# A change to a kernel

A Trainium2 kernel in Tile for eight cores. Each change is traced through the code before it is run; then its result is given, and at the end why.

## The inputs

From the reference program:

~~~python
D_MODEL = 1024
BATCH = 1
SEQ = 512
DEPTH = 2
D_MIX = D_MODEL
D_CONV = D_MIX // 2
CONV_WIDTH = 31
CONV_PAD = CONV_WIDTH // 2
HEAD_DIM = 64
N_Q_HEADS = (D_MIX - D_CONV) // HEAD_DIM
N_KV_HEADS = 2
GQA_GROUP = N_Q_HEADS // N_KV_HEADS
D_ATTN = N_Q_HEADS * HEAD_DIM
D_KV = N_KV_HEADS * HEAD_DIM
D_IN = 2 * D_CONV + D_ATTN + 2 * D_KV
WINDOW = 128
BLOCK = 128
D_FF = 2816
EPS = 1e-6
kernel_name = "hybrid_conformer_conv_swa_alibi_macaron"
_drawn_inputs = setup_float32
def setup_float32(seed: int = 0) -> dict:
    key = jax.random.key(0)
    ks = jax.random.split(key, 24)
    f32 = jnp.float32
    def nrm(k, shape, scale):
        return jax.random.normal(k, shape, f32) * scale
    def gain(k, shape):
        return 1.0 + 0.02 * jax.random.normal(k, shape, f32)
    return {
        "x": jax.random.normal(ks[0], (BATCH, SEQ, D_MODEL), f32),
        "ffn1_norm": gain(ks[1], (DEPTH, D_MODEL)),
        "ffn1_w_gate": nrm(ks[2], (DEPTH, D_MODEL, D_FF), D_MODEL ** -0.5),
        "ffn1_w_up": nrm(ks[3], (DEPTH, D_MODEL, D_FF), D_MODEL ** -0.5),
        "ffn1_w_down": nrm(ks[4], (DEPTH, D_FF, D_MODEL), D_FF ** -0.5),
        "mix_norm": gain(ks[5], (DEPTH, D_MODEL)),
        "w_in": nrm(ks[6], (DEPTH, D_MODEL, D_IN), D_MODEL ** -0.5),
        "conv_w": nrm(ks[7], (DEPTH, CONV_WIDTH, D_CONV), CONV_WIDTH ** -0.5),
        "conv_b": nrm(ks[8], (DEPTH, D_CONV), 0.01),
        "conv_ln_g": gain(ks[9], (DEPTH, D_CONV)),
        "conv_ln_b": nrm(ks[10], (DEPTH, D_CONV), 0.01),
        "attn_sink": nrm(ks[11], (DEPTH, N_Q_HEADS), 0.5),
        "out_norm_conv": gain(ks[12], (DEPTH, D_CONV)),
        "out_norm_attn": gain(ks[13], (DEPTH, D_ATTN)),
        "w_out": nrm(ks[14], (DEPTH, D_MIX, D_MODEL), D_MIX ** -0.5),
        "ffn2_norm": gain(ks[15], (DEPTH, D_MODEL)),
        "ffn2_w_gate": nrm(ks[16], (DEPTH, D_MODEL, D_FF), D_MODEL ** -0.5),
        "ffn2_w_up": nrm(ks[17], (DEPTH, D_MODEL, D_FF), D_MODEL ** -0.5),
        "ffn2_w_down": nrm(ks[18], (DEPTH, D_FF, D_MODEL), D_FF ** -0.5),
        "final_norm": gain(ks[19], (D_MODEL,)),
    }
def setup_float32(seed=0):
    import zlib
    import numpy as np
    out = dict(_drawn_inputs(seed))
    spreads = {}
    factors = {'ffn1_norm': 4.496,
     'conv_b': 3.895,
     'conv_ln_g': 12.707,
     'conv_ln_b': 27.69,
     'out_norm_conv': 18.704,
     'out_norm_attn': 16.702,
     'ffn2_norm': 7.03,
     'final_norm': 8.002}
    for name, (base, spread) in spreads.items():
        noise = np.random.default_rng([zlib.crc32(name.encode()), seed]).standard_normal(out[name].shape)
        drawn = base * np.exp(spread * noise) if base else spread * noise
        out[name] = __import__('jax').numpy.asarray(drawn.astype(out[name].dtype))
    for name, factor in factors.items():
        out[name] = (out[name] * factor).astype(out[name].dtype)
    return out
def setup_inputs():
    return {k: jnp.asarray(v).astype(jnp.bfloat16) for k, v in setup_float32(0).items()}
~~~

## The kernel

This version passes the check below. Parts that the changes do not touch are left out, as marked.

~~~python
import concourse.bass as bass
from concourse import mybir
BF = mybir.dt.bfloat16
F32 = mybir.dt.float32
I32 = mybir.dt.int32
ALU = mybir.AluOpType
ACTF = mybir.ActivationFunctionType
AX = mybir.AxisListType
D = 1024
SEQ = 512
NL = 2
C = 128
NC = 4
FF = 352
MT = [(0, 128), (128, 128), (256, 96)]
EPS = 1e-6
ALL = ("core_a", "core_b", "hbm")
def input_shard_spec():
    return {
        "ffn1_w_gate": (None, None, ALL),
        "ffn1_w_up": (None, None, ALL),
        "ffn1_w_down": (None, ALL, None),
# ... lines 23 to 37 left out
    def __init__(self):
        self.t = None
class Plan:
    def __init__(self):
        self.free = {}
        self.dma = 0.0
        self.recent = []
        self.begin = 1.6
        self.units = list(range(8))
        self.live = []
        self.now = 0.0
        self.seq = 0
    def find(self, k):
        return self.units[0] if self.units else None
    def grab(self, k):
        return self.units.pop(0)
    def give(self, key):
        self.units.append(key)
    def spawn(self, gen, prio, t=None):
        self.seq += 1
        item = [self.now if t is None else t, prio, self.seq, gen, None, None]
        self.live.append(item)
        self.step(item)
    def step(self, item, value=None):
        keep = self.now
        self.now = item[0]
        try:
            item[4] = item[3].send(value)
        except StopIteration:
            self.live.remove(item)
        self.now = keep
# ... lines 69 to 83 left out
    def keep_warm(self, t):
        f = self.free.get("PE", self.begin)
        n = int((t - f - 0.15) / FILL)
        if n <= 0 or not self.units:
            return
        for _ in range(n):
            self.filler(self.units[0])
        self.recent.append((f, f + n * FILL))
    def run(self):
        while self.live:
            best = None
            for item in self.live:
                t = self.start(item)
                if t is None:
                    continue
                key = (t if item[4][0] == "E" else t - 1e-3, item[1], item[2])
                if best is None or key < best[0]:
                    best = (key, item, t)
            assert best is not None, [i[4] for i in self.live]
            t0 = best[2]
            pick = best
            for item in self.live:
                t = self.start(item)
                if t is not None and item[4][0] == "E" and best[1][4][0] == "E" and item[4][1] == best[1][4][1] and t <= t0 + 0.1:
                    key = (item[1], t, item[2])
                    if key < (pick[1][1], pick[2], pick[1][2]):
                        pick = (None, item, t)
            item, t = pick[1], pick[2]
            value = None
            kind, a, b = item[4]
            if kind == "E" and a == "PE":
                self.keep_warm(t)
                busy = sum(min(y, t) - max(x, t - 3.4) for x, y in self.recent if y > t - 3.4)
                if busy < 1.25:
                    b = b * 1.55
                self.recent = [r for r in self.recent if r[1] > t - 3.4] + [(t, t + b)]
            if kind == "E":
                self.free[a] = t + b
                item[0] = t + b
                item[5] = a
            elif kind == "A":
                value = self.grab(a)
                item[0] = t
                item[5] = None
            else:
                item[0] = t
                if kind == "W":
                    item[5] = None
            self.step(item, value)
def PE(us):
    return ("E", "PE", us)
def DV(cols, k=0.00104):
    return ("E", "V", 0.065 + cols * k)
def AC(cols):
    return ("E", "A", 0.09 + cols * 0.00084)
def PL(cols):
    return ("E", "P", 0.36 + cols * 0.15)
def wait(ev):
    return ("W", ev, None)
def take(res):
    return ("A", res, None)
MM = 0.068
FILL = 0.22
PRIO = {k: 10 + i for i, k in enumerate(("1_0_01", "1_0_2", "1_0_3", "2_0_0", "2_0_1", "1_1_01", "2_0_23", "1_1_2", "1_1_3",
                                         "2_1_0", "2_1_1", "2_1_2", "2_1_3"))}
BUFS = {"hT": 3, "rb": 4, "gsc": 3, "fth": 3, "guq": 3, "cv": 3, "mx": 3, "pbx": 2}
ALIAS = {"srow": "row", "lnrow": "row", "ssr": "row", "sq0": "of", "junk": "of"}
SIZE = {"row": 2048, "of": 2048, "pbx": 4096, "hT": 1536, "gsc": 2048, "rr": 2048, "t1": 2048, "t2": 1024, "xsend": 512,
        "sq": 512, "xsf": 512}
class Kernel:
    def __init__(self, tc, ins, outs, pool, work, psum):
        self.tc, self.nc, self.ins, self.out = tc, tc.nc, ins, outs[0]
        self.pool, self.work, self.psum = pool, work, psum
        self.sem_i = 0
        self.loads = []
        self.held = []
        self.banks = [psum.tile([128, 512], F32, name=f"bank{i}", tag=f"bank{i}", bufs=1) for i in range(8)]
        self.plan = Plan()
        self.plan.filler = self.filler
    def rsq(self, t):
        self.nc.gpsimd.tensor_tensor(t, t, self.mhalf[:t.shape[0], :].to_broadcast(list(t.shape)), ALU.pow)
    def filler(self, key):
        self.nc.tensor.matmul(self.banks[key][:, 0:384], self.warm[:, 0:128], self.warm[:], start=True, stop=True)
    def P(self, shape, dt, name):
        return self.pool.tile(shape, dt, name=name)
    def W(self, shape, dt, tag, bufs=None):
# ... lines 170 to 177 left out
        t = self.work.tile([128, full // size], dt, name=name, tag=tag, bufs=bufs or BUFS.get(tag, 2))
# ... lines 179 to 183 left out
        return t
    def pget(self, shape, dt):
        n = 1
        for d in shape[1:]:
            n *= d
        size = n * (2 if dt == BF else 4)
        key = yield ("A", None, None)
        t = self.banks[key][:, 0:(size + 3) // 4]
        t = t[:shape[0]]
        if dt == BF:
            t = t.bitcast(BF)
        if len(shape) == 3:
            t = t.rearrange("p (a b) -> p a b", a=shape[1])
        self.held.append((t, key))
        return t
    def drop(self, t):
        for i, (o, key) in enumerate(self.held):
            if o is t:
                del self.held[i]
                self.plan.give(key)
                return
        raise KeyError
    def send(self, out_ap, in_ap, dur, ev=None, **kw):
        yield ("E", "P", 0.05)
        s = self.cc.sems[self.sem_i]
        self.sem_i += 1
        inc = self.cc.remote_dma_broadcast_einops(out_ap, in_ap, remote_sem=s, **kw)
        self.cc.wait_inc(s, inc, acquire=[out_ap])
        p = self.plan
        p.dma = max(p.dma, p.now + 0.5) + dur
        if ev is not None:
            ev.t = p.dma + 0.3
    def load(self, out, in_):
        i = self.nc.sync.dma_start(out=out, in_=in_)
        if len(self.loads) >= self.lag:
            self.tc.add_manual_dep(i.ins, self.loads[-self.lag].ins.name, mybir.DependencyInfo(mybir.DependencyClass.Sync, mybir.DependencyReason.DATA), reason="pace")
        self.loads.append(i)
    def load_ffn(self, l, n, first=False):
        nc, ins = self.nc, self.ins
# ... lines 223 to 247 left out
    def load_mix(self, l):
        nc, ins, pid = self.nc, self.ins, self.pid
        if l == 0:
            win = self.P([128, 8, 320], BF, f"win_{l}")
            wo = self.P([128, 8, 128], BF, f"wo_{l}")
        else:
            win, wo = self.wm[0]
        w = ins["w_in"][l].rearrange("(k p) c -> p k c", p=128)
        kv = self.kv
        offs = [pid * 64, pid * 64 + 512, pid * 64 + 1024, kv * 64 + 1536, kv * 64 + 1664]
        for i, o in enumerate(offs):
            self.load(win[:, :, i * 64:(i + 1) * 64], w[:, :, bass.ds(o, 64)])
        v = ins["w_out"][l].rearrange("(a r p) c -> a p r c", a=2, p=64)
        self.load(wo[0:64], v[0])
        self.load(wo[64:128], v[1])
        return win, wo
    def setup(self):
        nc, ins, pid = self.nc, self.ins, self.pid
        self.warm = self.P([128, 384], BF, "warm")
        nc.vector.memset(self.warm[:], 0.0)
        self.identf = self.P([128, 128], F32, "identf")
        di = self.P([128, 128], I32, "identi")
        nc.gpsimd.iota(di[:], pattern=[[-1, 128]], base=0, channel_multiplier=1)
        nc.vector.tensor_scalar(self.identf[:], di[:], 0, None, ALU.is_equal)
        self.ident = self.P([128, 128], BF, "ident")
        nc.vector.tensor_copy(self.ident[:], self.identf[:])
        self.ident4 = self.P([128, 128], BF, "ident4")
        nc.vector.tensor_scalar(self.ident4[:], self.identf[:], 4.0, None, ALU.mult)
        self.mhalf = self.P([128, 1], F32, "mhalf")
        nc.vector.memset(self.mhalf[:], -0.5)
# ... lines 278 to 283 left out
        self.onesh = self.P([9, 64], F32, "onesh")
        nc.vector.memset(self.onesh[:], 1.0 / 512)
        self.ysel = self.P([17, 2, 128], F32, "ysel")
        alt = self.W([17, 2], I32, "alt", 1)
        nc.gpsimd.iota(alt[:], pattern=[[1, 2]], base=0, channel_multiplier=1)
        row = self.W([17, 2], I32, "rowi", 1)
        nc.gpsimd.iota(row[:], pattern=[[0, 2]], base=0, channel_multiplier=1)
        alt2 = self.W([17, 2], I32, "alt2", 1)
        nc.vector.tensor_scalar(alt2[:], alt[:], 1, None, ALU.bitwise_and)
        alt3 = self.W([17, 2], F32, "alt3", 1)
        nc.vector.tensor_copy(alt3[:], alt2[:])
        low = self.W([17, 2], F32, "low", 1)
        nc.vector.tensor_scalar(low[:], row[:], 16, -1.0 / 512, ALU.is_lt, ALU.mult)
        nc.vector.tensor_mul(alt3[:], alt3[:], low[:])
        nc.vector.tensor_scalar(self.ysel[:], alt3[:].unsqueeze(2).to_broadcast([17, 2, 128]), 1.0 / 512, None, ALU.add)
        self.sel2b = self.P([128, 2], BF, "sel2b")
        nc.vector.memset(self.sel2b[:], 0.0)
        nc.vector.memset(self.sel2b[0:64, 0:1], 1.0)
        nc.vector.memset(self.sel2b[64:128, 1:2], 1.0)
        self.sel16 = self.P([128, 16], BF, "sel16")
        with nc.allow_low_precision("selector of ones and zeros"):
            nc.vector.tensor_reduce(self.sel16[:], self.identf[:].rearrange("q (r p) -> q p r", p=16), AX.X, ALU.add)
        self.stack = self.P([128, 64], F32, "stack")
        nc.vector.tensor_add(self.stack[:], self.identf[:, 0:64], self.identf[:, 64:128])
        self.h2 = self.P([128, 544], BF, "h2")
        nc.vector.memset(self.h2[:], 0.0)
        self.par = self.P([16, 128], BF, "par")
        nc.vector.memset(self.par[:], 0.0)
        self.cw = self.P([16, NL, 2, 64], BF, "cw")
        nc.vector.memset(self.cw[:], 0.0)
    def load_params(self):
        nc, ins, pid = self.nc, self.ins, self.pid
        par = self.par
        for i, (src, lo, n) in enumerate(((ins["mix_norm"], 0, 128), (ins["ffn2_norm"], 0, 128),
                                          (ins["ffn1_norm"][:, bass.ds(pid * 128, 128)], 0, 128), (ins["conv_b"], 0, 64),
                                          (ins["conv_ln_g"], 0, 64), (ins["conv_ln_b"], 0, 64),
                                          (ins["out_norm_conv"], 0, 64), (ins["out_norm_attn"], 64, 64))):
            nc.sync.dma_start(out=par[2 * i:2 * i + 2, lo:lo + n], in_=src[:, :])
        nc.sync.dma_start(out=self.cw[:, :, 0, :], in_=ins["conv_w"][:, 0:16].rearrange("l i c -> i l c"))
        nc.sync.dma_start(out=self.cw[0:15, :, 1, :], in_=ins["conv_w"][:, 16:31].rearrange("l i c -> i l c"))
        self.skb = self.P([128, 2], BF, "skb")
        nc.sync.dma_start(out=self.skb[:], in_=ins["attn_sink"].rearrange("l o -> (o l)").partition_broadcast(128))
        self.gfin = self.P([128, D], BF, "gfin")
    def setup2(self):
        nc, pid = self.nc, self.pid
        yield ("E", "P", 2.6)
        nc.gpsimd.memset(self.stA[:], D * EPS)
        nc.gpsimd.memset(self.stB[:], D * EPS)
        nc.gpsimd.memset(self.lnst[:, 0, :], 0.0)
        nc.gpsimd.memset(self.lnst[:, 1, :], 512 * EPS)
        nc.gpsimd.memset(self.yst[:], 512 * EPS)
        spare = self.spare
        di = spare[:, 0:768].bitcast(I32)
        yield ("E", "P", 0.5)
        nc.gpsimd.iota(di, pattern=[[-1, 384]], base=128, channel_multiplier=1)
        df = spare[:, 768:1536].bitcast(F32)
        yield DV(384)
        nc.vector.tensor_copy(df, di)
        ab = spare[:, 1536:2304].bitcast(F32)
        yield DV(384)
        nc.vector.scalar_tensor_tensor(ab, df, -1.0, df, ALU.mult, ALU.max)
        sl8 = self.P([128, 8], F32, "sl8")
        yield DV(64)
        for h in range(8):
            nc.vector.memset(sl8[:, h:h + 1], -(2.0 ** (-(h + 1))))
        slope = self.P([128, 1], F32, "slope")
        yield DV(384)
        nc.vector.tensor_copy(slope[:], sl8[:, bass.ds(pid, 1)])
        yield DV(384)
        nc.vector.tensor_scalar(df, ab, 128.5, -1e30, ALU.is_gt, ALU.mult)
        self.bias = self.P([128, 384], BF, "bias")
        yield DV(384)
        nc.vector.scalar_tensor_tensor(self.bias[:], ab, slope[:], df, ALU.mult, ALU.add)
        self.cd = []
        pars = self.P([128, 16], F32, "pars")
        p = (yield from self.pget([128, 16], BF))
        yield PE(0.1)
        nc.tensor.transpose(p, self.par[:], self.ident[0:16, 0:16])
        yield DV(16)
        nc.vector.tensor_copy(pars[:], p)
        yield DV(4)
        nc.vector.tensor_scalar(pars[:, 8:12], pars[:, 8:12], 0.5, None, ALU.mult)
        self.drop(p)
        self.g_mix, self.g_f2, self.g_f1, self.cb, self.lng, self.lnb, self.onc, self.ona = [pars[:, 2 * i:2 * i + 2] for i in range(8)]
        self.sink = self.P([128, 2], F32, "sink")
        yield DV(2)
        nc.vector.tensor_copy(self.sink[:], self.skb[:])
        for l in range(NL):
            pt = (yield from self.pget([128, 16], BF))
            yield PE(0.1)
            nc.tensor.transpose(pt, self.cw[:, l].rearrange("i a c -> i (a c)"), self.ident[0:16, 0:16])
            wt = self.P([128, 16], F32, f"cwt{l}")
            yield DV(16)
            nc.vector.tensor_scalar(wt[:], pt, 0.5, None, ALU.mult)
            self.drop(pt)
            cd = self.P([128, 16, 64], BF, f"cd{l}")
            yield ("E", "P", 1.9)
            nc.gpsimd.tensor_tensor(cd[:], self.stack[:].unsqueeze(1).to_broadcast([128, 16, 64]),
                                    wt[:].unsqueeze(2).to_broadcast([128, 16, 64]), ALU.mult)
            self.cd.append(cd)
    def rms_col(self, p, n, tag):
        v = self.W([128, n], F32, f"{tag}{n}", 4)
        yield DV(n)
        self.nc.vector.tensor_copy(v, p)
        self.drop(p)
        yield PL(n)
        self.rsq(v)
        return v
    def bcast(self, out, y, n=128):
        self.nc.tensor.matmul(out, y.to_broadcast([128, n]), self.identf[:], start=True, stop=True)
    def rms(self, st, g, ev, out, cols):
        nc = self.nc
        t0, n = g
        k = n // C
        yield wait(ev)
        out[3].t = self.plan.now
        p = (yield from self.pget([128, k], F32))
        yield PE(0.15 * k)
        for i in range(k):
            nc.tensor.matmul(p[:, i:i + 1], st[:, t0 + i * C:t0 + (i + 1) * C], self.onesd[:, 0:1], start=True, stop=True)
        y = (yield from self.rms_col(p, k, "rm"))
        out[1] = y
        out[4].t = self.plan.now
        b = (yield from self.pget([128, n], F32))
        yield PE(0.25 * k)
        for i in range(k):
            self.bcast(b[:, i * C:(i + 1) * C], y[:, i:i + 1])
        rb = self.W([128, n], F32, "rb")
        yield AC(n)
        nc.scalar.copy(rb, b)
        self.drop(b)
        out[0] = rb
        out[2].t = self.plan.now
    def rms_task(self, st, g, ev, prio, cols=False):
        out = [None, None, Event(), Event(), Event()]
        self.plan.spawn(self.rms(st, g, ev, out, cols), prio)
        return out
    def start_loads(self):
        nc, ins, pid = self.nc, self.ins, self.pid
        x = ins["x"][0]
        g8 = self.P([8, 128], BF, "g8")
# ... lines 425 to 427 left out
        xt = [wd[:, 0, :], wd[:, 1, :], wd[:, 2, :], wg[:].rearrange("p a b -> p (a b)")[:, 0:D]]
        def lx(t, eng):
            eng.dma_start(out=xt[t], in_=x[t * 128:(t + 1) * 128])
        def lp(i, eng):
            eng.dma_start(out=parts[i][0], in_=parts[i][1])
# ... lines 433 to 444 left out
        xo = self.spare[:, 2304:2816].rearrange("p (t f) -> p t f", t=NC)
        nc.sync.dma_start(out=xo, in_=x[:, bass.ds(pid * 128, 128)].rearrange("(t p) f -> p t f", p=128))
        return xt, g8, xo, w
    def start_x(self, t, xt, ev):
        nc = self.nc
        yield wait(ev)
        if t == 0:
            p = (yield from self.pget([128, 8], BF))
            yield PE(0.1)
            nc.tensor.transpose(p, self.g8[:], self.ident[0:8, 0:8])
            self.g8c = self.P([128, 8], F32, "g8c")
            yield DV(8)
            nc.vector.tensor_copy(self.g8c[:], p)
            self.drop(p)
            self.ss = self.P([128, NC], F32, "ss")
        sq = self.W([128, D], BF, "sq0", 2)
        yield AC(1024)
        nc.scalar.activation(sq, xt[t], ACTF.Square, scale=1.0 / 32, accum_out=self.ss[:, t:t + 1])
        p = (yield from self.pget([128, 8, 128], BF))
        yield PE(0.8)
        for k in range(8):
            nc.tensor.transpose(p[:, k, :], xt[t][:, k * 128:(k + 1) * 128], self.ident[:])
        yield DV(1024)
        nc.vector.tensor_tensor(self.xgS[t // 2][:, :, (t % 2) * C:(t % 2) * C + C], p[:],
                                self.g8c[:].unsqueeze(2).to_broadcast([128, 8, 128]), ALU.mult)
        self.drop(p)
    def start_r(self, t0, k, out):
        nc = self.nc
        v = self.W([128, k], F32, f"ss1{k}", 2)
        yield DV(k)
        nc.vector.tensor_scalar(v, self.ss[:, t0:t0 + k], EPS, None, ALU.add)
        yield PL(k)
        self.rsq(v)
        b = (yield from self.pget([128, k * C], F32))
        yield PE(0.25 * k)
        for i in range(k):
            nc.tensor.matmul(b[:, i * C:(i + 1) * C], v[:, i:i + 1].to_broadcast([128, 128]), self.identf[:], start=True, stop=True)
        rb = self.W([128, k * C], F32, "rb")
        yield AC(k * C)
        nc.scalar.copy(rb, b)
        self.drop(b)
        out[0] = rb
    def pr(self, bufs, g):
        t0, n = g
        return bufs[t0 // 256][:, :, t0 % 256:t0 % 256 + n]
    def evict(self, p, hT, m, M, n, rb, ev, left, done):
        nc = self.nc
        yield wait(ev)
        gs = self.W([128, 2, n], F32, "gsc")
        yield DV(2 * n)
        rb = rb[0]
        nc.vector.tensor_tensor(gs[:M], p[:M], rb[:M].unsqueeze(1).to_broadcast([M, 2, n]), ALU.mult)
        self.drop(p)
        th = self.W([128, n], F32, "fth")
        yield AC(n)
# ... lines 500 to 503 left out
        yield DV(n)
        nc.vector.scalar_tensor_tensor(hT[:M, m, :], th[:M], 1.0, q[:M], ALU.add, ALU.mult)
        left.append(m)
        if len(left) == 3:
            done.t = self.plan.now
    def ffn(self, w, xgs, g, ready, rout, pe, k_outer, prio, arrive, last):
        nc = self.nc
        wg, wu, wd = w
        n = g[1]
        yield wait(ready)
        yield wait(pe)
        xg = self.pr(xgs, g)
        hT = self.W([128, 3, n], BF, "hT")
        left, done = [], Event()
        if k_outer:
            ps = []
            for _ in MT:
                ps.append((yield from self.pget([128, 2, n], F32)))
            for k in range(8):
                yield PE(6 * MM * n / 128)
                for m, (o, M) in enumerate(MT):
                    for j, ww in enumerate((wg, wu)):
                        nc.tensor.matmul(ps[m][:M, j, :], ww[:, k, o:o + M], xg[:, k, :], start=k == 0 and j == 0, stop=k == 7,
                                         skip_group_check=True)
            for m, (o, M) in enumerate(MT):
                self.plan.spawn(self.evict(ps[m], hT, m, M, n, rout, rout[2], left, done), prio)
        else:
            for m, (o, M) in enumerate(MT):
                p = (yield from self.pget([128, 2, n], F32))
                for j, ww in enumerate((wg, wu)):
                    yield PE(8 * MM * n / 128)
                    for k in range(8):
                        nc.tensor.matmul(p[:M, j, :], ww[:, k, o:o + M], xg[:, k, :], start=k == 0, stop=k == 7)
                self.plan.spawn(self.evict(p, hT, m, M, n, rout, rout[2], left, done), prio)
        if xgs is self.xgS and g[0] == 3 * C:
            self.w2[0] = self.load_ffn(0, 2)
        self.pe_turn()
        yield wait(done)
        if last:
            yield from self.last_down(wd, hT, g, arrive)
# ... lines 544 to 546 left out
        state = []
        out = Event()
        def ev(oo, p):
            if oo % 2 == 0 or n == 256:
                yield AC(512)
                nc.scalar.copy(pb[:, per * oo:per * oo + per, :], p[:])
            else:
                yield DV(256)
                nc.vector.tensor_copy(pb[:, 4:6, :], p[:, 0:2])
                yield AC(256)
                nc.scalar.copy(pb[:, 6:8, :], p[:, 2:4])
            self.drop(p)
            state.append(oo)
            if len(state) == 8 // per:
                out.t = self.plan.now
        for oo in range(8 // per):
            p = (yield from self.pget([128, per, n], F32))
            for i in range(per):
                o = per * oo + i
                yield PE(3 * MM * n / 128)
                for m, (_, M) in enumerate(MT):
                    nc.tensor.matmul(p[:, i, :], wd[:M, m, o * 128:(o + 1) * 128], hT[:M, m, :], start=m == 0, stop=m == 2)
            self.plan.spawn(ev(oo, p), prio)
        yield wait(out)
        yield from self.send(self.pr(self.R, g), pb, 0.73 * n / 128, arrive, rearrange="R p S f -> S p R f")
    def pe_turn(self):
        self.turn.t = self.plan.now
    def reduce(self, g, ev):
        nc = self.nc
        t0, n = g
        yield wait(ev)
        R, x = self.pr(self.R, g), self.x[:, t0:t0 + n]
        t1 = self.W([128, 4, n], BF, "t1")
# ... lines 580 to 587 left out
        yield DV(n)
        nc.vector.scalar_tensor_tensor(x, t3, 0.25, x, ALU.mult, ALU.add)
    def gather(self, g, gain, l, xgs, st, ev, evs, prio):
        nc = self.nc
# ... lines 592 to 595 left out
        def stat():
            yield AC(n)
            nc.scalar.activation(sq, x, ACTF.Square)
            p = (yield from self.pget([1, n], F32))
            yield PE(MM * n / 128 + 0.05)
            nc.tensor.matmul(p, self.ones[:], sq, start=True, stop=True)
            sr = self.W([1, n], F32, "srow")
            yield AC(n)
            nc.scalar.copy(sr, p)
            self.drop(p)
            yield from self.send(st[0:8, t0:t0 + n], sr, 0.03, evs, repeat="R p f -> S (R p) f")
        yield AC(n)
        nc.scalar.activation(xs, x, ACTF.Copy, scale=gain[:, l:l + 1])
        self.plan.spawn(stat(), prio)
        yield from self.send(self.pr(xgs, g), xs, 0.73 * n / 128, ev, repeat="R p f -> S p R f")
    def win(self, l, g, ev, rout, done, prio):
        nc = self.nc
        t0, n = g
        k2 = n // C
        yield wait(ev)
        yield wait(rout[3])
        win, xg = self.wm[l][0], self.pr(self.xgA, g)
        sl = slice(t0, t0 + n)
# ... lines 619 to 625 left out
        for i in range(k2):
            for k in range(8):
                nc.tensor.matmul(v[:, i, :], xg[:, k, i * C:(i + 1) * C], win[:, k, 256:320], start=k == 0, stop=k == 7)
        yield wait(rout[2])
        rb = rout[0]
        gt = self.W([64, n], F32, "gt")
# ... lines 632 to 642 left out
        self.drop(p)
        yield wait(rout[4])
        y = rout[1]
        for i in range(k2):
# ... lines 647 to 650 left out
    def win_gate(self, l, g, gt, ar, done, prio):
        nc = self.nc
        t0, n = g
        yield AC(n)
        nc.scalar.activation(gt, gt, ACTF.Tanh, scale=0.5)
        z = 1 if t0 == 0 else 0
        yield ("E", "V", 0.02)
        yield DV(n)
        nc.vector.scalar_tensor_tensor(self.h2[0:64, 15 + t0:15 + t0 + n], gt, 1.0, ar, ALU.add, ALU.mult)
        yield DV(n)
        nc.vector.scalar_tensor_tensor(self.h2[64:128, t0 - 1 + z:t0 - 1 + n], gt[:, z:], 1.0, ar[:, z:], ALU.add, ALU.mult)
        done[0].t = self.plan.now
    def conv(self, l, g, ev, arrive):
        nc = self.nc
        t0, n = g
        yield wait(ev)
        p = (yield from self.pget([64, n], F32))
        cd = self.cd[l]
# ... lines 669 to 689 left out
    def attn(self, l, b, yt, ysq, off, ev, done):
# ... lines 691 to 693 left out
        bo = (lo - (b - 1)) * C
        yield wait(ev)
        s = (yield from self.pget([128, 384], F32))
        yield PE(2 * MM * n / 128)
# ... lines 698 to 735 left out
        yield AC(C)
        nc.scalar.activation(yt[64:128, off:off + C], po[64:128], ACTF.Copy, scale=self.ona[64:128, l:l + 1])
        yield AC(C)
        nc.scalar.activation(ysq[64:128, off:off + C], po[64:128], ACTF.Square)
        self.drop(po)
        done.t = self.plan.now
    def conv2(self, l, g, yt, ysq, ev, attn_done, arrY, arrS, prio):
        nc = self.nc
        t0, n = g
        k = n // C
        st = self.lnst
        yield wait(ev)
        q = (yield from self.pget([128, 2, k], F32))
        yield PE(0.3 * k)
        for a in range(2):
            for i in range(k):
                nc.tensor.matmul(q[:, a, i:i + 1], st[:, a, t0 + i * C:t0 + (i + 1) * C], self.onesh[:, 0:1], start=True, stop=True)
        m = self.W([128, 2, k], F32, f"lnm{k}")
        yield DV(2)
        nc.vector.tensor_copy(m, q)
        self.drop(q)
        m2 = self.W([128, k], F32, f"lnm2{k}")
        yield DV(2)
# ... lines 759 to 762 left out
        yield DV(1)
        nc.vector.tensor_scalar(ve, ve, EPS, None, ALU.max)
        yield PL(k)
        self.rsq(ve)
        pm = (yield from self.pget([64, n], F32))
        yield PE(0.25 * k)
        for i in range(k):
# ... lines 770 to 772 left out
        nc.vector.tensor_sub(z1, self.cv[t0], pm)
        self.drop(pm)
        pr = (yield from self.pget([64, n], F32))
        yield PE(0.25 * k)
        for i in range(k):
            self.bcast(pr[:, i * C:(i + 1) * C], ve[:, i:i + 1], 64)
        yield DV(n)
        nc.vector.tensor_mul(z1, z1, pr)
        self.drop(pr)
        th = self.W([64, n], F32, "lth")
        yield AC(n)
        nc.scalar.activation(th, z1, ACTF.Tanh, scale=self.lng[0:64, l:l + 1], bias=self.lnb[0:64, l:l + 1])
        zz = self.W([64, n], F32, "zz")
        yield DV(n)
        nc.vector.tensor_scalar(zz, z1, self.lng[0:64, l:l + 1], self.lnb[0:64, l:l + 1], ALU.mult, ALU.add)
        yield DV(n)
        nc.vector.scalar_tensor_tensor(th, th, 1.0, zz, ALU.add, ALU.mult)
        for a in attn_done:
            yield wait(a)
        def stat():
            yield AC(n)
            nc.scalar.activation(ysq[0:64, :], th, ACTF.Square)
            s = (yield from self.pget([2, n], F32))
            yield PE(MM * n / 128 + 0.05)
            nc.tensor.matmul(s, self.sel2b[:], ysq, start=True, stop=True)
            sr = self.W([2, n], F32, "ssr")
            yield AC(n)
            nc.scalar.copy(sr, s)
            self.drop(s)
            yield from self.send(self.yst[0:16, t0:t0 + n], sr, 0.03, arrS, repeat="R p f -> S (R p) f")
        self.plan.spawn(stat(), prio)
        yield DV(n)
        nc.vector.tensor_scalar(yt[0:64, :], th, self.onc[0:64, l:l + 1], None, ALU.mult)
        yield from self.send(self.pr(self.Y, g), yt, 0.73 * n / 128, arrY, repeat="R p f -> S p R f")
    def wout(self, l, g, arrY, arrS, ev, evs, prio, last):
        nc = self.nc
        t0, n = g
        k = n // C
        wo, Y, st = self.wm[l][1], self.pr(self.Y, g), self.yst
        rr = self.W([128, 2, n], F32, "rr")
        rdone, rnear = Event(), Event()
        def scales():
            yield wait(arrS)
            p = (yield from self.pget([128, 2, k], F32))
            yield PE(0.15 * k)
            for i in range(k):
                nc.tensor.matmul(p[:, :, i], st[:, t0 + i * C:t0 + (i + 1) * C], self.ysel[:, :, 0], start=True, stop=True)
            rnear.t = self.plan.now
            y = self.W([128, 2, k], F32, f"ry{k}")
            yield DV(2)
            nc.vector.tensor_copy(y, p)
            self.drop(p)
            yield PL(2 * k)
            self.rsq(y.rearrange("p a k -> p (a k)"))
            b = (yield from self.pget([128, 2, n], F32))
            yield PE(0.5 * k)
            for a in range(2):
# ... lines 830 to 832 left out
            nc.scalar.copy(rr, b)
            self.drop(b)
            rdone.t = self.plan.now
        self.plan.spawn(scales(), prio)
        yield wait(arrY)
        yield wait(rnear)
        pw = (yield from self.pget([128, 2, 256], F32))
        pv = (yield from self.pget([128, 2, 256], F32))
        po, pa = pw[:, 0, :n], pv[:, 0, :n]
        yield PE(12 * MM * n / 128)
        for r in range(8):
            nc.tensor.matmul(po, wo[0:64, r, :], Y[0:64, r, :], start=r == 0, stop=r == 7, skip_group_check=True)
            nc.tensor.matmul(pa, wo[64:128, r, :], Y[64:128, r, :], start=r == 0, stop=r == 7, skip_group_check=True)
        yield wait(rdone)
        t = self.W([128, n], F32, "wo1")
        yield DV(n)
        nc.vector.tensor_mul(t, po, rr[:, 0, :])
        self.drop(pw)
        t2 = self.W([128, n], F32, "wo2")
        yield DV(n)
        nc.vector.tensor_mul(t2, pa, rr[:, 1, :])
        self.drop(pv)
        x = self.x[:, t0:t0 + n]
        yield DV(n)
# ... lines 857 to 859 left out
        if last:
            self.plan.spawn(self.last_x(g), prio + 5)
        yield from self.gather(g, self.g_f2, l, self.xgB, self.stB, ev, evs, prio)
    def last_down(self, wd, hT, g, arrive):
        nc = self.nc
# ... lines 865 to 867 left out
        for f in range(2):
            p = (yield from self.pget([128, 512], F32))
            yield PE(12 * MM)
            for m, (_, M) in enumerate(MT):
                nc.tensor.matmul(p[:], hT[:M, m, :], wd[:M, m, f * 512:(f + 1) * 512], start=m == 0, stop=m == 2)
            parts.append(p)
        yield AC(512)
        nc.scalar.copy(pb[:, 0:512], parts[0][:])
        self.drop(parts[0])
        yield DV(256)
        nc.vector.tensor_copy(pb[:, 512:768], parts[1][:, 0:256])
        yield AC(256)
        nc.scalar.copy(pb[:, 768:1024], parts[1][:, 256:512])
        self.drop(parts[1])
        yield from self.send(self.Rf[c], pb, 0.73, arrive, rearrange="R (S p) f -> S (R p) f")
    def last_x(self, g):
        t0, n = g
        k = n // C
        xs = self.W([128, 8, k, 16], BF, "xsf")
        yield AC(n)
        self.nc.scalar.copy(xs, self.x[:, t0:t0 + n].rearrange("p (k s q) -> p s k q", k=k, s=8))
        yield from self.send(self.Xr[:, :, t0 // C:t0 // C + k, :], xs, 0.1 * k, None, rearrange="R p S k q -> S p R k q")
    def finish(self, c, ev):
        nc = self.nc
        yield wait(ev)
        pf = []
        for f in range(2):
            pf.append((yield from self.pget([16, 512], F32)))
        ss = self.W([16, 2], F32, "ssf")
        junk = self.W([16, 512], BF, "junk")
        for f in range(2):
            yield PE(8 * MM)
            for r in range(4):
                nc.tensor.matmul(pf[f][:, r * 128:(r + 1) * 128], self.Xr[:, 4 * f + r, c, :], self.ident4[:],
                                 start=r == 0, stop=False, skip_group_check=True)
            nc.tensor.matmul(pf[f][:], self.sel16[:], self.Rf[c][:, f * 512:(f + 1) * 512], start=False, stop=True,
                             skip_group_check=True)
            yield AC(512)
            nc.scalar.activation(junk, pf[f][:], ACTF.Square, scale=0.25, accum_out=ss[:, f:f + 1])
        s1 = self.W([128, 1], F32, "s1f")
        yield DV(60)
        nc.vector.tensor_scalar(s1[0:16], ss[:, 0:1], ss[:, 1:2], 1.0 / D, ALU.add, ALU.mult)
        y = self.W([16, 1], F32, "s2f")
        yield DV(1)
        nc.vector.tensor_scalar(y, s1[0:16], EPS, None, ALU.add)
        yield PL(1)
        self.rsq(y)
        of = self.W([16, D], BF, "of")
        for f in range(2):
            fs = slice(f * 512, (f + 1) * 512)
            yield DV(512)
            nc.vector.scalar_tensor_tensor(of[:, fs], pf[f][:], y, self.gfin[0:16, fs], ALU.mult, ALU.mult)
            self.drop(pf[f])
        yield from self.send(self.O[c], of, 0.73, None, repeat="R p f -> S (R p) f")
        nc.sync.dma_start(out=self.out[0, c * C:(c + 1) * C, :], in_=self.O[c])
    def run(self):
        nc, tc = self.nc, self.tc
        self.pid = nc.partition_id()
        self.kv = self.pid // 4
        self.lag = 2
        two = range(2)
        self.xgA = [self.P([128, 8, 256], BF, f"xgA{c}") for c in two]
        self.xgB = [self.P([128, 8, 256], BF, f"xgB{c}") for c in two]
        self.xgC = [self.P([128, 8, 256], BF, f"xgC{c}") for c in two]
        self.R = [self.P([128, 8, 256], BF, f"R{c}") for c in two]
        self.Y = [self.P([128, 8, 256], BF, f"Y{c}") for c in two]
        self.yst = self.P([17, SEQ], F32, "yst")
        self.lnst = self.P([9, 2, SEQ], F32, "lnst")
        self.stA = self.P([9, SEQ], F32, "stA")
        self.stB = self.P([9, SEQ], F32, "stB")
        self.Xr = self.P([128, 8, NC, 16], BF, "Xr")
        self.Rf = [self.R[c // 2][:, (c % 2) * 4:(c % 2) * 4 + 4, :].rearrange("p a b -> p (a b)") for c in range(NC)]
        self.O = [self.xgC[c // 2][:, (c % 2) * 4:(c % 2) * 4 + 4, :].rearrange("p a b -> p (a b)") for c in range(NC)]
        self.qT = self.P([64, SEQ], BF, "qT")
        self.kT = self.P([64, SEQ], BF, "kT")
        self.v = self.P([128, NC, 64], BF, "v")
        self.cv = {}
        self.turn = Event()
        self.w21 = (self.P([128, 8, FF], BF, "wg2_1"), self.P([128, 8, FF], BF, "wu2_1"), self.P([128, 3, D], BF, "wd2_1"))
        self.w20 = (self.P([128, 8, FF], BF, "wg2_0"), self.P([128, 8, FF], BF, "wu2_0"), self.P([128, 3, D], BF, "wd2_0"))
        self.xgS = [w[:].rearrange("p a b -> p (a b)")[:, 0:2048].rearrange("p (k f) -> p k f", k=8) for w in self.w20[:2]]
        xt, self.g8, xo, w10 = self.start_loads()
        self.setup()
        self.load_params()
        shared = [t[:] for t in (*self.xgA, *self.xgB, *self.xgC, *self.R, *self.Y, self.yst, self.lnst, self.stA, self.stB,
                                 self.Xr)]
        with tc.collective(replica_groups=[list(range(8))], shared_outs=shared, sems=90) as cc:
            self.cc = cc
            self.w10 = w10
            self.wm = [None, None]
            w1, w2 = [w10, None], [None, None]
            ET = mybir.EngineType
            with tc.manual_schedule(engines={ET.PE, ET.Activation, ET.DVE, ET.Pool}):
                self.flow(xt, xo, w1, w2)
    def flow(self, xt, xo, w1, w2):
        plan = self.plan
        self.w2 = w2
        G = {"01": (0, 256), "0": (0, 128), "1": (128, 128), "2": (256, 128), "3": (384, 128), "23": (256, 256)}
        E = {}
        def ev(name):
            return E.setdefault(name, Event())
        def startup():
            for t in range(NC):
                e = Event()
                e.t = (3.6, 4.4, 9.2, 12.2)[t]
                yield from self.start_x(t, xt, e)
                if t == 1:
                    out = [None, None, ev("r1_0_01")]
                    E["rout1_0_01"] = out
                    plan.spawn(chain(self.start_r(0, 2, out), out), 1)
                    ev("x1_0_01").t = max(plan.now, 7.5)
                if t > 1:
                    out = [None, None, ev(f"r1_0_{t}")]
                    E[f"rout1_0_{t}"] = out
                    plan.spawn(chain(self.start_r(t, 1, out), out), 1)
                    ev(f"x1_0_{t}").t = plan.now
            self.wm[0] = self.load_mix(0)
            plan.spawn(later(), 8)
        def later():
            e = Event()
            e.t = 12.0
            yield wait(e)
            yield from self.setup2()
            p = (yield from self.pget([128, NC, 128], BF))
            yield PE(0.3)
            for t in range(NC):
                self.nc.tensor.transpose(p[:, t, :], xo[:, t, :], self.ident[:])
            self.x = self.P([128, SEQ], F32, "xres")
            yield DV(512)
            self.nc.vector.tensor_copy(self.x[:], p.rearrange("p a b -> p (a b)"))
            self.drop(p)
            ev("setup").t = plan.now
        def chain(gen, out):
            yield from gen
            out[2].t = plan.now
        def ffn_seq(l, n, groups):
            for i, s in enumerate(groups):
                g = G[s]
                key = f"{n}_{l}_{s}"
                last = n == 2 and l == NL - 1
                first = n == 1 and l == 0
                if not first:
                    E["rout" + key] = self.rms_task(self.stA if n == 1 else self.stB, g, ev("st" + key), 2)
                w = (w1 if n == 1 else w2)[l]
                pe = Event()
                pe.t = 0.0
                prio = 10 + i + (100 if n == 2 else 0) + l * 1000
                prio = PRIO[key]
                yield from wrapped_ffn(w, n, l, s, key, g, last, False, prio)
        def wrapped_ffn(w, n, l, s, key, g, last, ko, prio):
            ready = ev("x" + key)
            yield wait(ready)
            z = Event()
            z.t = 0.0
            nxt = Event()
            self.turn = nxt
            def body():
                yield from self.ffn(w, (self.xgC if l else self.xgS) if n == 1 else self.xgB, g, ready, E["rout" + key], z, ko, prio, ev("A" + key), last)
                if n == 1 and s == "3" and l == 0:
                    w1[1] = self.load_ffn(1, 1)
                ev("F" + key).t = plan.now
            plan.spawn(body(), prio)
            yield wait(nxt)
        def rg(l, n, s):
            g = G[s]
            key = f"{n}_{l}_{s}"
            yield wait(ev("setup"))
            yield from self.reduce(g, ev("A" + key))
            if n == 1:
                yield from self.gather(g, self.g_mix, l, self.xgA, self.stA, ev(f"xm_{l}_{s}"), ev(f"stm_{l}_{s}"), 3)
            else:
                nk = {"0": "0", "1": "1", "23": "23"}[s]
                yield from self.gather(g, self.g_f1, 1, self.xgC, self.stA, ev(f"x1h_{nk}"), ev(f"st1h_{nk}"), 3)
        def both(a, b, c):
            yield wait(a)
            yield wait(b)
            c.t = plan.now
        def mix(l):
            last = l == NL - 1
            yt = {s: self.W([128, G[s][1]], BF, "yt" + s, 1) for s in ("0", "1", "23")}
            ysq = {s: self.W([128, G[s][1]], BF, "ysq" + s, 1) for s in ("0", "1", "23")}
            for s, p in (("01", 3), ("2", 4), ("3", 5)):
                plan.spawn(rg(l, 1, s), p)
                r = self.rms_task(self.stA, G[s], ev(f"stm_{l}_{s}"), p, True)
                plan.spawn(self.win(l, G[s], ev(f"xm_{l}_{s}"), r, (ev(f"h_{l}_{s}"), ev(f"q_{l}_{s}")), p), p)
            for s, src, p in (("0", "01", 3), ("1", "2", 4), ("23", "3", 5)):
                bl = [(int(c), i) for i, c in enumerate(s)]
                plan.spawn(self.conv(l, G[s], ev(f"h_{l}_{src}"), ev(f"ln_{l}_{s}")), p)
                done = []
                for b, i in bl:
                    d = Event()
                    done.append(d)
                    plan.spawn(self.attn(l, b, yt[s], ysq[s], i * C, ev(f"q_{l}_{src}"), d), p)
                plan.spawn(self.conv2(l, G[s], yt[s], ysq[s], ev(f"ln_{l}_{s}"), done, ev(f"Y_{l}_{s}"), ev(f"ys_{l}_{s}"), p), p)
                plan.spawn(self.wout(l, G[s], ev(f"Y_{l}_{s}"), ev(f"ys_{l}_{s}"), ev(f"xw_{l}_{s}"), ev(f"stw_{l}_{s}"), p, last), p)
        def main():
            for l in range(NL):
                last = l == NL - 1
                if l == 1:
                    E["x1_1_01"] = Event()
                    plan.spawn(both(ev("x1h_0"), ev("x1h_1"), E["x1_1_01"]), 1)
                    E["st1_1_01"] = Event()
                    plan.spawn(both(ev("st1h_0"), ev("st1h_1"), E["st1_1_01"]), 1)
                    for s in ("2", "3"):
                        E[f"x1_1_{s}"] = ev("x1h_23")
                        E[f"st1_1_{s}"] = ev("st1h_23")
                groups = ("01", "2", "3")
                seq = ffn_seq(l, 1, groups)
                started = mix_later(l)
                plan.spawn(started, 1)
                yield from seq
                g2 = ("0", "1", "2", "3") if last else ("0", "1", "23")
                for s in g2:
                    src = "23" if s in "23" else s
                    E[f"x2_{l}_{s}"] = ev(f"xw_{l}_{src}")
                    E[f"st2_{l}_{s}"] = ev(f"stw_{l}_{src}")
                    if last:
                        plan.spawn(self.finish(int(s), ev(f"A2_{l}_{s}")), 2)
                    else:
                        plan.spawn(rg(l, 2, s), 4)
                yield from ffn_seq(l, 2, g2)
                if not last:
                    self.wm[1] = self.load_mix(1)
                    w2[1] = self.load_ffn(1, 2)
                    self.load(self.gfin[:], self.ins["final_norm"][:].partition_broadcast(128))
                    plan.spawn(scale_gain(), 50)
        def scale_gain():
            e = Event()
            e.t = plan.now + 20.0
            yield wait(e)
            yield DV(512)
            self.nc.vector.tensor_scalar(self.gfin[:], self.gfin[:], 0.25, None, ALU.mult)
        def mix_later(l):
            yield wait(ev(f"A1_{l}_01"))
            mix(l)
        plan.spawn(startup(), 1, 0.0)
        plan.spawn(main(), 1, 0.0)
        plan.run()
def kernel(tc, ins, outs):
    with (
        tc.sbuf_pool(name="keep", bufs=1) as pool,
        tc.sbuf_pool(name="work", bufs=2) as work,
        tc.psum_pool(name="psum", bufs=2) as psum,
    ):
        Kernel(tc, ins, outs, pool, work, psum).run()
~~~

## The check

Each version is built for the chip and then run in the instruction-level simulator with its race detector on. The run must end, and the outputs must be finite and agree with the reference within bounds. A version can fail by a data race, a semaphore race, a deadlock, NaN or inf, wrong values, a read of memory that it has not written, or a refusal by the build. The simulator fills memory that was never written with NaN and refuses most reads of bytes that still belong to an earlier tile. Tile gives a tile its slot at its first write; tiles of one tag take their slots in the order in which the code first writes them, while other ready work may be reordered; a deadlock over slots is found when the kernel is built.

## Change 1, to the kernel above

~~~diff
--- before.py
+++ after.py
@@ -326,12 +326,22 @@
         self.gfin = self.P([128, D], BF, "gfin")
     def setup2(self):
         nc, pid = self.nc, self.pid
-        yield ("E", "P", 2.6)
-        nc.gpsimd.memset(self.stA[:], D * EPS)
-        nc.gpsimd.memset(self.stB[:], D * EPS)
-        nc.gpsimd.memset(self.lnst[:, 0, :], 0.0)
-        nc.gpsimd.memset(self.lnst[:, 1, :], 512 * EPS)
-        nc.gpsimd.memset(self.yst[:], 512 * EPS)
+        self.cd = []
+        pars = self.P([128, 16], F32, "pars")
+        p = (yield from self.pget([128, 16], BF))
+        yield PE(0.1)
+        nc.tensor.transpose(p, self.par[:], self.ident[0:16, 0:16])
+        yield DV(16)
+        nc.vector.tensor_copy(pars[:], p)
+        yield DV(4)
+        nc.vector.tensor_scalar(pars[:, 8:12], pars[:, 8:12], 0.5, None, ALU.mult)
+        self.drop(p)
+        self.g_mix, self.g_f2, self.g_f1, self.cb, self.lng, self.lnb, self.onc, self.ona = [pars[:, 2 * i:2 * i + 2] for i in range(8)]
+        self.sink = self.P([128, 2], F32, "sink")
+        yield DV(2)
+        nc.vector.tensor_copy(self.sink[:], self.skb[:])
+    def setup3(self):
+        nc, pid = self.nc, self.pid
         spare = self.spare
         di = spare[:, 0:768].bitcast(I32)
         yield ("E", "P", 0.5)
@@ -354,20 +364,6 @@
         self.bias = self.P([128, 384], BF, "bias")
         yield DV(384)
         nc.vector.scalar_tensor_tensor(self.bias[:], ab, slope[:], df, ALU.mult, ALU.add)
-        self.cd = []
-        pars = self.P([128, 16], F32, "pars")
-        p = (yield from self.pget([128, 16], BF))
-        yield PE(0.1)
-        nc.tensor.transpose(p, self.par[:], self.ident[0:16, 0:16])
-        yield DV(16)
-        nc.vector.tensor_copy(pars[:], p)
-        yield DV(4)
-        nc.vector.tensor_scalar(pars[:, 8:12], pars[:, 8:12], 0.5, None, ALU.mult)
-        self.drop(p)
-        self.g_mix, self.g_f2, self.g_f1, self.cb, self.lng, self.lnb, self.onc, self.ona = [pars[:, 2 * i:2 * i + 2] for i in range(8)]
-        self.sink = self.P([128, 2], F32, "sink")
-        yield DV(2)
-        nc.vector.tensor_copy(self.sink[:], self.skb[:])
         for l in range(NL):
             pt = (yield from self.pget([128, 16], BF))
             yield PE(0.1)
@@ -982,7 +978,18 @@
                     plan.spawn(chain(self.start_r(t, 1, out), out), 1)
                     ev(f"x1_0_{t}").t = plan.now
             self.wm[0] = self.load_mix(0)
-            plan.spawn(later(), 8)
+            plan.spawn(later(), 0)
+        def clear():
+            nc = self.nc
+            e = Event()
+            e.t = 9.0
+            yield wait(e)
+            yield ("E", "P", 2.4)
+            nc.gpsimd.memset(self.stA[:], D * EPS)
+            nc.gpsimd.memset(self.stB[:], D * EPS)
+            nc.gpsimd.memset(self.lnst[:, 0, :], 0.0)
+            nc.gpsimd.memset(self.lnst[:, 1, :], 512 * EPS)
+            nc.gpsimd.memset(self.yst[:], 512 * EPS)
         def later():
             e = Event()
             e.t = 12.0
@@ -997,6 +1004,7 @@
             self.nc.vector.tensor_copy(self.x[:], p.rearrange("p a b -> p (a b)"))
             self.drop(p)
             ev("setup").t = plan.now
+            yield from self.setup3()
         def chain(gen, out):
             yield from gen
             out[2].t = plan.now
@@ -1100,6 +1108,7 @@
         def mix_later(l):
             yield wait(ev(f"A1_{l}_01"))
             mix(l)
+        plan.spawn(clear(), 1, 0.0)
         plan.spawn(startup(), 1, 0.0)
         plan.spawn(main(), 1, 0.0)
         plan.run()
~~~

### Trace

**Step 1. The hunks in order.**
- `setup2` loses five Pool memsets on `stA`, `stB`, `lnst` and `yst`. It begins instead with `self.cd = []`, the `pars` transpose (one PSUM bank), the eight gain slices and `sink`.
- A new `setup3` holds the rest: `di`, `df`, `ab` in `spare[:, 0:2304]`, `sl8`, `slope`, `bias`, then `cwt{l}` and `cd{l}`.
- The block that moved to `setup2` is deleted from its old place.
- `later()` is spawned at priority 0 instead of 8. A new `clear()` waits for planned time 9.0 and issues the five memsets.
- `later()` runs `setup3` after `ev("setup").t = plan.now`.
- `clear()` is spawned first, at time 0.0 and priority 1.

**Step 2. New names and generators.** `spawn` calls `step`, which sends None; `clear` runs to `yield wait(e)` with `e.t = 9.0`. After `yield ("E", "P", 2.4)` it emits the five memsets and ends, and StopIteration removes the item. `nc = self.nc` is bound locally and `self` comes from `flow`. `setup2` still binds `self.cd` before `setup3` appends. `pars`, `sink`, `bias`, `slope`, `sl8`, `cwt0`, `cwt1`, `cd0` and `cd1` are each still allocated once in `keep`, so space does not grow. Operands and engines are as they were: Pool memsets on SBUF, a BF transpose into a BF bitcast bank, a DVE read of PSUM.

**Step 3. Is a gain or `sink` read before it exists?** `rg` does `yield wait(ev("setup"))` before it evaluates `self.g_mix`. `later` finishes `setup2` and writes `self.x` before setting that event. The layer-1 and attention uses are further downstream. `self.par` and `skb` are written by DMAs emitted in `load_params`, before `flow`. Those reads are covered.

**Step 4. `cd` and `bias` no longer precede "setup". Can `conv` or `attn` be emitted first?** `conv` does `yield wait(ev)`, then `pget`, then `cd = self.cd[l]`. An early arrival would be an IndexError at build time. The question is one of planned times, estimated here.
- `later` is spawned after `start_x(3)`, whose event is 12.2: ACT 0.95, PE 0.8 and DV 1.13 bring it to about 15 to 16.
- The `pars` transpose, the x transposes and their copies take about 2 to 4 with PE waits, so "setup" is near 18 to 20.
- `setup3`: Pool 0.5, five DV(384) at 0.46 and DV(64) at 0.13, about 3 without contention. `bias` is near 22 to 24.
- Then for each layer a transpose, DV(16) and Pool 1.9: `cd[0]` near 25 to 27, `cd[1]` two or three later.

The consumer's path: `x1_0_01` is at least 7.5. Gate and up cost 3 × 2 × 8 × 0.068 × 2 = 6.5, the evicts follow, and down costs 8 × 3 × 0.068 × 2 = 3.3, giving about 20. The send adds 0.5 + 1.46 + 0.3, so A1_0_01 is near 22 to 23. Then `reduce` (several DVE passes, partly left out), `gather` with another 2.3 of transfer, and `win`, which has at least eight accumulation steps per projection. `h_0_01` and `q_0_01` come near 30 or later.

These events also cannot precede "setup", because `reduce` is behind it. From "setup" `setup3` needs about 8 to 9 with light contention; the reduce-to-win path needs about 2.5 + 0.3 + 2.3 + 3 or more, and it starts at the later of "setup" and A1. Priority 0 favours `setup3` on ties within 0.1. `cd[0]` is first by some microseconds, though the left-out parts keep this from being exact.

**Step 5. Does `spare` overlap something loaded before `setup3` writes it?** `self.spare` is bound in left-out lines. The printed views end at column 2816 and `xo` occupies 2304:2816, disjoint from the scratch 0:2304. `load_ffn(0, 2)` is emitted when group "3" ends its gate and up products. `load_mix(1)` and `load_ffn(1, 2)` come after the whole of layer 0's FFN2, far behind `setup3`. The passing code already used this scratch at about planned time 15 to 18; the move shifts it by a few microseconds. The unseen binding is not guessed at.

**Step 6. Can a remote write meet the new memsets?** The remote writes into `stA[0:8]` start in `stat`, after a core's `reduce`, which needs every core's R partial. Each core issues its partial through `send` on Pool, near 20, while the memsets are at 9.0. Does the memset complete before that send? Between them on Pool comes the `rsq` of `start_r(2, 1)`, behind `start_x(2)` with event 9.2, so after about 11. Its result feeds PE, then `nc.scalar.copy(rb, b)` on ACT, and the later ACT copies into `pb` precede the send.

The Trainium skill's GPSIMD page warns that consecutive Pool instructions are no barrier between Q7 cores. Yet each core starts the next instruction only after its own share of the last, and completion needs all eight cores. The completed `rsq` over 128 partitions therefore implies that the memset shares are done on every core. The chain closes the question for all five buffers: `stB`, `lnst` and `yst` are written remotely later still.

**Step 7. Initial contents.** Row 8 of `stA` and `stB`, row 8 of `lnst` and row 16 of `yst` keep their constants, and rows below are overwritten by the sends. The memsets now precede every statistic send by more than before. No read of them moved earlier than "setup".

**Step 8. Queue neighbours.** In `clear` the Pool memsets have no inputs to wait for. The Pool `iota` in `setup3` writes scratch whose binding is in left-out lines. The two `cd` multiplies wait for a DVE `wt`, which waits for a PE transpose of `self.cw`; none of these waits for a later Pool instruction. A send queued behind a `cd` multiply is only delayed. In `setup2` and `setup3` each bank obtained with `pget` is returned by `drop` within the same generator, and neither setup part holds one while asking for another. The shifted plan also changes interleavings of rotating work tags such as `gsc` and `rb`. No added tile uses such a tag, and emission still follows each task's dataflow, but a full slot trace cannot be formed with parts left out.

**Step 9. Weighing.** No certain fault was found. The riskiest new access is `cd = self.cd[l]` in `conv`, closed by `yield wait(ev)` on `h_0_01`, which lies behind reduce, gather transfer and `win`, while `setup3` continues at priority 0. The moved memsets are ordered before the partial sends. A residual risk is a slot cycle from the changed interleaving. The forecast is that the version passes.

Verdict before the run: it passes the check (chance of passing: 80 in 100).

### Result

The version passed the check.

## Why change 1 passed

A near version failed with a data race:

~~~text
concourse.bass_interp.WorkerRaceCondition: Worker process crashed during simulation: 1 (exit code 1), 2 (exit code 1), 3 (exit code 1), 4 (exit code 1), 5 (exit code 1), 6 (exit code 1), 7 (exit code 1), 8 (exit code 1)
Worker 1 raised bass_rust.RaceCondition: Multi-core race on stA_130: prior op issued by core 0, current op issued by core 2 (detected on core 0)
WRITE(stA_130) without proper synchronization with prior op WRITE(stA_130) which is core 0 Pool instruction #12, but this WRITE is only synchronized with core 0 Pool instructions through #11.
[cut]
~~~

From that version to this one:

~~~diff
--- before.py
+++ after.py
@@ -343,10 +343,4 @@
     def setup3(self):
         nc, pid = self.nc, self.pid
-        yield ("E", "P", 2.6)
-        nc.gpsimd.memset(self.stA[:], D * EPS)
-        nc.gpsimd.memset(self.stB[:], D * EPS)
-        nc.gpsimd.memset(self.lnst[:, 0, :], 0.0)
-        nc.gpsimd.memset(self.lnst[:, 1, :], 512 * EPS)
-        nc.gpsimd.memset(self.yst[:], 512 * EPS)
         spare = self.spare
         di = spare[:, 0:768].bitcast(I32)
@@ -985,5 +979,16 @@
                     ev(f"x1_0_{t}").t = plan.now
             self.wm[0] = self.load_mix(0)
-            plan.spawn(later(), 8)
+            plan.spawn(later(), 0)
+        def clear():
+            nc = self.nc
+            e = Event()
+            e.t = 9.0
+            yield wait(e)
+            yield ("E", "P", 2.4)
+            nc.gpsimd.memset(self.stA[:], D * EPS)
+            nc.gpsimd.memset(self.stB[:], D * EPS)
+            nc.gpsimd.memset(self.lnst[:, 0, :], 0.0)
+            nc.gpsimd.memset(self.lnst[:, 1, :], 512 * EPS)
+            nc.gpsimd.memset(self.yst[:], 512 * EPS)
         def later():
             e = Event()
@@ -1104,4 +1109,5 @@
             yield wait(ev(f"A1_{l}_01"))
             mix(l)
+        plan.spawn(clear(), 1, 0.0)
         plan.spawn(startup(), 1, 0.0)
         plan.spawn(main(), 1, 0.0)
~~~

The place most easily broken is the memset of `stA` against the peers' statistic rows: `nc.gpsimd.memset(self.stA[:], D * EPS)` covers all nine rows, and `stat` on every core pushes into `st[0:8, t0:t0 + n]`. Nothing in `stat` waits for the receiver's memset. The order comes indirectly: a peer reaches `stat` only after `reduce`, whose read of `R` waits for the counts that all the cores' pushes add, among them the push of this core's partial, sent through Pool.

So the memset must stand in Pool order ahead of that first partial send. `clear()` puts it there with `e.t = 9.0`, while by the printed costs the partial is planned near 20. The later Pool `rsq` of `start_r`, and the PE and ACT work behind it, carry its completion towards that send.

The near version had the five memsets at the head of `setup3`, behind the "setup" event, with `later()` at priority 8. Its message says core 2's write of `stA_130` was ordered only after core 0's Pool instructions through #11, and the clashing write was #12. The message gives no source line. In the printed code each push fills only its sender's own row of `stA`, so the one write of core 0 that can meet core 2's row there is the memset, and #12 is that memset. Which instruction #11 is, the message does not show. The ordering rule comes from the message and the code.

On a chip. No chip run of this version is shown, and a pass in the simulator leaves that open.

The trace in hindsight. The forecast was right. Step 6 decided it, with the chain memset, `rsq`, PE, ACT, partial send, peers' `stat`; the near version's message confirms that this is the live risk. Step 9 nevertheless named `cd = self.cd[l]` the riskiest access and gave the memsets one clause.

These statements are false. Step 5: "already used this scratch at about planned time 15 to 18". By step 4's start of 15 to 16, plus 2.6 for the memsets, 0.5 for the `iota` and about 2.5 on DVE, the old use ran to about 21. Step 5 also puts `load_mix(1)` and `load_ffn(1, 2)` "after the whole of layer 0's FFN2": `wrapped_ffn` returns at `pe_turn`, so they follow only the last group's gate and up products, and its down products are still to come; they remain far behind `setup3`. Step 6 speaks of "all five buffers": there are five memsets, on four buffers.

The pass settles the doubts on `cd` order and a slot cycle for this build. Step 5's binding of `spare` and step 4's times for `reduce` and `win` rested on left-out lines or estimates.

To carry over. When initial memsets of a buffer that other cores write remotely are moved, check that they stay ahead, on the issuing engine, of the local send whose arrival lets the peers write that buffer, and that later work which that send waits for carries their completion.
